# A change to a kernel

A Trainium2 kernel in raw Bass. Each change is traced through the code before it is run; then its result is given, and at the end why.

## The inputs

From the reference program:

~~~python
D_MODEL = 1024
BATCH = 1
SEQ = 512
DEPTH = 1
CHUNK = 64
EPS = 1e-6
A_HEADS = 8
A_HEAD_DIM = 64
A_WIDTH = A_HEADS * A_HEAD_DIM
A_LEFT_CHUNKS = 8
A_MAX_REL = 128
B_HEADS = 8
B_KEY_DIM = 64
B_VAL_DIM = 64
B_KWIDTH = B_HEADS * B_KEY_DIM
B_VWIDTH = B_HEADS * B_VAL_DIM
C_HEADS = 8
C_Q_RANK = 256
C_KV_RANK = 128
C_NOPE = 64
C_ROPE = 32
C_V = 64
C_WIDTH = C_HEADS * C_V
C_QBLOCK = 128
ROPE_BASE = 10000.0
N_BRANCH = 3
BRANCH_WIDTH = 512
D_FF = 4 * D_MODEL
IN_SPLIT_SIZES = (A_WIDTH, A_WIDTH, A_WIDTH,
                  B_KWIDTH, B_KWIDTH, B_VWIDTH, B_VWIDTH,
                  C_Q_RANK, C_KV_RANK, C_ROPE,
                  N_BRANCH * D_MODEL)
IN_COLS = sum(IN_SPLIT_SIZES)
DEPTH_2 = 2
HEAD_DIM = 64
N_FOX_HEADS = D_MODEL // (2 * HEAD_DIM)
N_RET_HEADS = D_MODEL // (2 * HEAD_DIM)
FOX_WIDTH = N_FOX_HEADS * HEAD_DIM
RET_WIDTH = N_RET_HEADS * HEAD_DIM
MIX_WIDTH = FOX_WIDTH + RET_WIDTH
D_FF_2 = -(-8 * D_MODEL // (3 * 128)) * 128
CONV_WIDTH = 3
def setup_inputs(seed=0):
    out = dict(first_inputs(seed))
    for name, value in second_inputs(seed + 1).items():
        if name != "x":
            out[name + "_2"] = value
    return out
def setup_inputs(seed=0):
    import zlib
    import numpy as np
    out = dict(_drawn_inputs(seed))
    spreads = {}
    factors = {'rel_bias': 8.766,
     'mla_q_norm_g': 7.885,
     'mla_kv_norm_g': 6.112,
     'forget_bias_2': 25.696,
     'conv_b_2': 8.0,
     'ple_norm_w_2': 5.489,
     'hgrn_norm_g': 6.527}
    for name, (base, spread) in spreads.items():
        noise = np.random.default_rng([zlib.crc32(name.encode()), seed]).standard_normal(out[name].shape)
        drawn = base * np.exp(spread * noise) if base else spread * noise
        out[name] = __import__('jax').numpy.asarray(drawn.astype(out[name].dtype))
    for name, factor in factors.items():
        out[name] = (out[name] * factor).astype(out[name].dtype)
    return out
~~~

## The kernel

This version passes the check below. Parts that the changes do not touch are left out, as marked.

~~~python
import numpy as np
import concourse.bass as bass
from concourse import mybir
F32 = mybir.dt.float32
F32R = mybir.dt.float32r
U32 = mybir.dt.uint32
I32 = mybir.dt.int32
ALU = mybir.AluOpType
ACT = mybir.ActivationFunctionType
AX = mybir.AxisListType
P = 128
T = 512
D = 1024
KD = D // P
# ... lines 15 to 21 left out
LAYERS = 2
# ... lines 23 to 39 left out
N_PANELS = N_BLOCK1 + LAYERS * PER_LAYER
# ... lines 41 to 45 left out
for _name, _n in [("one", 1), ("eps", 1), ("gn_eps", 1), ("inv_freq", 1), ("mix_g", KD), ("ffn_g", KD), ("q_g", 2), ("kv_g", 1),
                  ("hgrn_g", 1), ("lb", PAIRS), ("mid_g", KD), ("final_g", KD), ("mid_attn", KD), ("attn_w", LAYERS * KD), ("ffn_w", LAYERS * KD),
                  ("ple_w", LAYERS * KD), ("f_bias", LAYERS), ("conv_b", LAYERS * FT2), ("conv_w", LAYERS * FT2 * 3)]:
# ... lines 49 to 51 left out
def build(nc, dram, out):
# ... lines 53 to 72 left out
    probs = sb("probs", [P, 2, T])
# ... lines 74 to 138 left out
    def attn_tiles(l):
        return (y_hi, y_lo, 4) if l else (act_hi, act_lo, 0)
# ... lines 141 to 146 left out
    def S(name, start=0):
# ... lines 148 to 180 left out
    with block as blk:
        @blk.sync
        def _(sp):
# ... lines 184 to 223 left out
            for l in range(LAYERS):
# ... lines 225 to 234 left out
        def _(pe):
# ... lines 236 to 578 left out
            for l in range(LAYERS):
                layer = l * PER_LAYER
                attn_in, attn_base = attn_tiles(l)[0:2], attn_tiles(l)[2]
# ... lines 582 to 684 left out
        def _(act):
# ... lines 686 to 735 left out
            def norm_tile(r, k, odd, gains, i0=0, dst=(act_hi, act_lo, 0)):
                norm_high(r, k, gains, i0, dst)
                norm_square(r, k, odd)
# ... lines 739 to 951 left out
            split_ahead(0, 0, N_O, 8, lambda k, odd: norm_tile(1, k, odd, "ffn_g"))
            three_more(0, 0, N_FF)
            norm_factor(1)
            def hidden_chunk(i, last, skip=0):
# ... lines 956 to 964 left out
                split_ahead(i * 8, i * 16, N_FF + 8, 8, lambda k, odd: norm_tile(2, k, odd, "mid_attn") if last else None)
# ... lines 966 to 972 left out
            for l in range(LAYERS):
# ... lines 974 to 1000 left out
                                act.dma_start(swapped[l][j][to:to + HD // 2, :], wab[at:at + HD // 2, p + (r_query, r_key)[j], :]
                                              ).then_inc(S(f"r_swap{j}"), 16)
                    def weights(qt):
                        if qt < 4:
                            high(half + p * 2, full + p * 4, N_BLOCK1 + O_R + LOOK + qt)
                    softmax_pair(pair + 8, weights, gates_r, -1.0)
                for p in range(PAIRS):
                    pair_f(p)
                act.wait_ge(gemm_done, full + panel_done(N_BLOCK1 + O_O - 1))
                for p in range(1, PAIRS):
                    act.dma_start(decay_tile[p][:, :, :], dram["decay"][p]).then_inc(S(f"decay_loaded{p}"), 16)
                for j in range(2):
                    high(half, full, N_BLOCK1 + O_O + LOOK + j)
                for p in range(PAIRS):
                    in_place(ACT.Silu, "r_g", "r_gsilu", l * 4 + p, wb[:, p + 4, :])
                ln_exp_table()
                for p in range(PAIRS):
                    act.wait_ge(S("r_pv"), l * 4 + (p + 1))
                    nc.scalar.copy(wa[:, p, :], ret_out[p % 2][:, :])
                    nc.scalar.activation(square_r(p), ret_out[p % 2][:, :], ACT.Square).then_inc(S("r_sq"), 1)
                for p in range(PAIRS):
                    act.wait_ge(S("r_var"), l * 4 + (p + 1))
                    factor(square_r(p), ret_bank[p], 1.0, "gn_eps").then_inc(S("r_rstd"), 1)
                for j in range(KD):
                    if j < KD - 2:
                        high(half, full, N_BLOCK1 + O_O + LOOK + 2 + j)
                    norm_tile(l * 3 + 3, j, j % 2, "ffn_w", l * KD)
                three_more(half, full, N_BLOCK1 + O_FFN[0])
                norm_factor(l * 3 + 3)
                act.dma_start(wv[:, 0:2, :], dram["p"][l]).then_inc(S("e_loaded"), 16)
                done = 0
                for ch, count in enumerate(CHUNKS2):
                    first = N_BLOCK1 + O_FFN[ch]
                    def two_tiles(i, skip=0):
                        for j in range(4):
                            if j >= skip:
                                high(half + i * 2, full + i * 4, first + LOOK + j)
                            if j % 2:
                                act.wait_ge(S("h_conv"), l * FT2 + i * 2 + (done + j // 2 + 1))
                                nc.scalar.activation(probs_t[:, 1, :], probs_t[:, 0, :],
                                                     ACT.Gelu).then_inc(S("h_gelu"), 1)
                                high_of_tile("h", l * FT2 + i * 2 + (done + j // 2), y_hi[:, i * 2 + j // 2, :],
                                             probs[:, 0, :])
                    if ch == 0:
                        two_tiles(0, 3)
                    with act.Fori(1 if ch == 0 else 0, count // 2) as i:
                        two_tiles(i)
                    if ch == 2:
                        ln_exp_table()
                    split_ahead(half, full, first + 2 * count, 8, None if ch < 2 else
                                lambda k, odd: norm_tile(l * 3 + 4, k, odd, "ple_w", l * KD))
                    if ch == 0:
                        act.wait_ge(S("e_loaded"), l * 16 + 16)
                        for k in range(2):
                            nc.scalar.copy(y_hi[:, 8 + k, :], wv[:, k, :]).then_inc(S("e_hi"), 1)
                    done += count
                for m in range(KD):
                    if m % 3 == 0:
                        high(half, full, N_BLOCK1 + O_PLE + LOOK + m // 3)
                    if m in (2, 5, 7):
                        act.wait_ge(gemm_done, full + panel_done(N_BLOCK1 + O_PLE + m // 3))
                    else:
                        act.wait_ge(S("e_done"), l * 5 + (1, 2, 0, 3, 4, 0, 5)[m])
                    settle(act)
                    nc.scalar.copy(wa[:, m, :], acc[:, ple_bank[m], :]).then_inc(S("e_free"), 1)
                    if m == 6:
                        act.drain().then_inc(acc_free, 2)
                act.drain().then_inc(acc_free, 1)
                three_more(half, full, N_BLOCK1 + O_GATE)
                norm_factor(l * 3 + 4)
                def last_norm(j):
                    act.wait_ge(S("norm_x"), 8 * KD - KD + j + 1)
                    settle(act)
                    if j < 6:
                        nc.scalar.activation(wb[:, j, :], x[:, j, :], ACT.Copy, scale=par("final_g", j)
                                             ).then_inc(S("norm_hi"), 1)
                    if j < KD - 1:
                        act.wait_ge(S("norm_added", 2), 8 * KD + j + 1)
                    square = probs_t[:, j % 2, :] if j < 5 else last_squares[j - 5]
                    nc.scalar.activation(square, x[:, j, :], ACT.Square).then_inc(S("norm_sq"), 1)
# ... lines 1081 to 1086 stand in the diff
                    if j == KD - 2 and l + 1 < LAYERS:
# ... lines 1088 to 1094 stand in the diff
                        high(half, full, N_BLOCK1 + PER_LAYER + LOOK + j)
                    norm_factor(l * 3 + 5)
                else:
                    last_norm(KD - 1)
            act.wait_ge(S("norm_sum"), 9)
            nc.scalar.activation(rstd[:, :], sc[:, 0, :], ACT.Ln, bias=par("eps"), scale=1.0 / D)
            act.drain()
            nc.scalar.activation(last_rstd, rstd[:, :], ACT.Exp, scale=-0.5).then_inc(S("norm_rstd"), 1)
            nc.scalar.activation(rstd[:, :], rstd[:, :], ACT.Exp, scale=-0.5).then_inc(S("last_rstd"), 1)
            for ready, i, k in (("out_ready", 2, 3), ("out_ready", 4, 5), ("out_ready_too", 2, 1), ("out_ready", 6, 7)):
                act.wait_ge(S(ready), i)
                act.dma_start(out[k * P:(k + 1) * P, :], wb[:, k, :]).then_inc(S("out_stored"), 16)
            act.wait_ge(S("out_stored"), 16 * KD)
        @blk.vector
        def _(dve):
            v = nc.vector
            dve.wait_ge(started, 1)
            def each(layer, first, count, body):
                fours = count // 4 if count >= 8 else 0
                if fours:
                    with dve.Fori(0, fours) as i:
                        for j in range(4):
                            body(layer + i * 4 + (first + j), (first + j) % 4, i * 4 + j)
                for j in range(4 * fours, count):
                    body(layer + (first + j), (first + j) % 4, j)
            def evacuate(layer, first, count, dst_of, signal=None):
                def one(n, slot, i):
                    dve.wait_ge(gemm_done, panel_done(n))
                    v.tensor_tensor(dst_of(i), acc[:, slot, :], rstd[:, :], ALU.mult).then_inc(acc_free, 1)
                    if signal:
                        dve.drain().then_inc(S(signal), 1)
                each(layer, first, count, one)
            def add_to_x(layer, first, normed=None):
                def one(n, slot, i):
                    dve.wait_ge(gemm_done, panel_done(n))
                    v.tensor_tensor(x[:, i, :], x[:, i, :], acc[:, slot, :], ALU.add).then_inc(acc_free, 1)
                    if normed:
                        dve.drain().then_inc(S("norm_x"), 1)
                        norm_tile(normed[0], i, slot % 2 ^ first % 2, *normed[1:])
                if normed:
                    norm_start(normed[0] == 2)
                each(layer, first, 8, one)
                if normed:
                    norm_end()
            def low_of_tile(name, k, src, hi, lo):
                dve.wait_ge(S(name + "_hi"), k + 1)
                v.tensor_tensor(lo, src, hi, ALU.subtract).then_inc(S(name + "_split"), 1)
                dve.drain()
            def norm_start(both=False):
                v.memset(probs[:, 0:2 if both else 1, :], 0.0)
                dve.drain()
            def norm_low(r, k, gains, i0=0, dst=(act_hi, act_lo, 0)):
                dve.wait_ge(S("norm_hi"), r * 8 + k + 1)
                hi, lo = (half[:, dst[2] + k, :] for half in dst[0:2])
                v.scalar_tensor_tensor(lo, x[:, k, :], par(gains, i0 + k), hi,
                                       ALU.mult, ALU.subtract).then_inc(S("norm_split"), 1)
            def norm_add(r, k, odd):
                dve.wait_ge(S("norm_sq"), r * 8 + k + 1)
                last = v.tensor_tensor(probs[:, 0, :], probs[:, 0, :], probs_t[:, odd, :], ALU.add)
                if r == 2:
                    last = v.tensor_tensor(probs[:, 1, :], probs[:, 1, :], mid_squares[odd], ALU.add)
                last.then_inc(S("norm_added", 2), 1)
            def norm_tile(r, k, odd, gains, i0=0, dst=(act_hi, act_lo, 0)):
                if gains:
                    norm_low(r, k, gains, i0, dst)
                norm_add(r, k, odd)
            def norm_end():
                dve.drain().then_inc(S("norm_total"), 1)
            def split_here(src, tile, done):
                v.tensor_copy(y_hi[:, tile, :], src)
                dve.drain()
                v.tensor_tensor(y_lo[:, tile, :], src, y_hi[:, tile, :], ALU.subtract).then_inc(S(done), 1)
            def copy_values(name, pair, bank):
                dve.wait_ge(S(name + "_vt"), pair + 1)
                v.tensor_copy(vcur[:, :, :], bank.rearrange("p (t f) -> p t f", f=P)).then_inc(S(name + "_v"), 1)
            def guest(n, slot, dst, signal=None):
                dve.wait_ge(gemm_done, panel_done(n))
                v.tensor_tensor(dst, acc[:, slot, :], rstd[:, :], ALU.mult).then_inc(acc_free, 1)
                dve.drain()
                if signal:
# ... lines 1175 to 1232 left out
            for k in range(KD):
# ... lines 1234 to 1237 left out
                norm_low(0, k, "mix_g")
            for k in range(KD):
                norm_add(0, k, k % 2)
# ... lines 1241 to 1244 left out
            gains = [params[:, PARAMS[name][0]:PARAMS[name][0] + KD] for name in ("mid_attn", "mid_g", "attn_w")]
# ... lines 1246 to 1346 left out
            def pair_b(p, last):
# ... lines 1348 to 1353 left out
                def collect(n):
# ... lines 1355 to 1359 left out
                    elif h < P:
                        mask = masks[:, n - 3, :].bitcast(U32).rearrange("p (o b h) -> p o b h", o=1, h=h)
                    for hh in range(2):
# ... lines 1363 to 1365 left out
                        elif h == 256:
                            last = v.tensor_copy(s_256[:, hh, :, :], bank.rearrange("p (i q) -> p i q", i=2))
                        elif h == P:
# ... lines 1369 to 1529 left out
            for l in range(LAYERS):
# ... lines 1531 to 1613 left out
                for p in range(PAIRS):
                    pair_f(p)
                def decayed(p):
                    pair = l * 4 + p
                    dve.wait_ge(S("r_vt"), pair + 1)
                    heads = value_bank.rearrange("p (h f) -> p h f", f=HD)
                    v.tensor_reduce(head_sums[:, :, 0], heads, AX.X, ALU.add, negate=True)
                    dve.drain()
                    v.scalar_tensor_tensor(v_ret[p % 2].rearrange("p t (h f) -> p (t h) f", f=HD),
                                           head_sums[:, :, :].broadcast_to([P, 2 * TT, HD]), 1.0 / HD, heads,
                                           ALU.mult, ALU.add).then_inc(S("r_v"), 1)
                    dve.wait_ge(S(f"decay_loaded{p}"), l * 16 + 16)
                    for u in range(8):
                        jt, hh = divmod(u, 2)
                        w = T - jt * P
                        dve.wait_ge(S("r_s"), pair * 8 + (u + 1))
                        v.tensor_tensor(s_ret[p % 2][hh][:, s_off[jt]:s_off[jt] + w], lev_bank[u % 4][:, 0:w],
                                        decay_tile[p][:, hh, 0:w], ALU.mult).then_inc(S("r_sfree", 4), 1)
                    dve.drain().then_inc(S("r_st", 1), 1)
                for p in range(PAIRS):
                    decayed(p)
                dve.wait_ge(S("r_gsilu"), l * 4 + 4)
                for p in range(PAIRS):
                    dve.wait_ge(S("r_sq"), l * 4 + (p + 1))
                    v.tensor_tensor(wb[:, p + 4, :], wb[:, p + 4, :], wa[:, p, :], ALU.mult)
                dve.drain()
                for p in range(PAIRS):
                    o = wa[:, p, :]
                    dve.wait_ge(S("r_rstd"), l * 4 + (p + 1))
                    v.tensor_tensor(o, wb[:, p + 4, :], square_r(p), ALU.mult)
                    dve.drain()
                    split_here(o, p + 4, "r_y")
                    dve.drain()
                add_to_x(layer, N_BLOCK1 + O_O, (l * 3 + 3, "ffn_w", l * KD))
                dve.wait_ge(S("norm_rstd"), l * 3 + 4)
                settle(dve)
                v.memset(padded[:, 0:2], 0.0)
                done = 0
                for ch, tiles in enumerate(CHUNKS2):
                    first = N_BLOCK1 + O_FFN[ch]
                    with dve.Fori(0, tiles // 2) as i:
                        for j in range(2):
                            n = layer + i * 4 + (first + 2 * j)
                            slot = (first + 2 * j) % 4
                            tile = l * FT2 + i * 2 + (done + j)
                            y_tile = i * 2 + j
                            conv = probs_t[:, 0, :]
                            dve.wait_ge(gemm_done, panel_done(n))
                            v.tensor_tensor(padded[:, 2:T + 2], acc[:, slot, :], rstd[:, :], ALU.mult).then_inc(acc_free, 1)
                            dve.drain()
                            v.tensor_scalar(conv, padded[:, 0:T], par("conv_w", tile * 3), par("conv_b", tile),
                                            ALU.mult, ALU.add)
                            dve.drain()
                            v.scalar_tensor_tensor(conv, padded[:, 1:T + 1], par("conv_w", tile * 3 + 1), conv,
                                                   ALU.mult, ALU.add)
                            dve.drain()
                            v.scalar_tensor_tensor(conv, padded[:, 2:T + 2], par("conv_w", tile * 3 + 2), conv,
                                                   ALU.mult, ALU.add).then_inc(S("h_conv"), 1)
                            dve.wait_ge(S("h_gelu"), tile + 1)
                            v.tensor_tensor(probs_t[:, 1, :], probs_t[:, 1, :], rstd[:, :], ALU.mult)
                            dve.drain()
                            dve.wait_ge(gemm_done, panel_done(n + 1))
                            v.tensor_tensor(probs[:, 0, :], acc[:, (slot + 1) % 4, :], probs_t[:, 1, :],
                                            ALU.mult).then_inc(acc_free, 1)
                            dve.drain().then_inc(S("h_h"), 1)
                            low_of_tile("h", tile, probs[:, 0, :], y_hi[:, y_tile, :], y_lo[:, y_tile, :])
                    add_to_x(layer, first + 2 * tiles, (l * 3 + 4, "ple_w", l * KD) if ch == 2 else None)
                    if ch == 0:
                        for k in range(2):
                            dve.wait_ge(S("e_hi"), l * 2 + (k + 1))
                            v.tensor_tensor(y_lo[:, 8 + k, :], wv[:, k, :], y_hi[:, 8 + k, :],
                                            ALU.subtract).then_inc(S("e_split"), 1)
                    done += tiles
                dve.wait_ge(S("norm_rstd"), l * 3 + 5)
                settle(dve)
                dve.wait_ge(S("e_free"), l * 8 + 8)
                settle(dve)
                norm_start()
                def gate_panel(j):
                    guest(layer + (N_BLOCK1 + O_GATE + j), (O_GATE + j) % 4, wb[:, j, :], "e_g")
# ... lines 1694 to 1711 stand in the diff
                        norm_add(8, j - 1, (j - 1) % 2)
                if l + 1 < LAYERS:
                    norm_end()
            dve.wait_ge(S("norm_rstd"), 9)
            for k in range(2, KD):
                if k < 6:
                    last = v.tensor_tensor(wb[:, k, :], wb[:, k, :], last_rstd, ALU.mult)
                else:
                    last = v.scalar_tensor_tensor(wb[:, k, :], x[:, k, :], par("final_g", k), last_rstd,
                                                  ALU.mult, ALU.mult)
                last.then_inc(S("out_ready"), 1)
        @blk.gpsimd
        def _(pool):
            for name, start in starts.items():
                pool.sem_inc(sems[name], start)
            pool.sem_inc(started, 1)
            def low(n, slot, width=1024, start=0, stop=None):
                pool.wait_ge(hi_done, n + 1)
                stop = stop or width
                for at in range(start, stop, 256):
                    cut = slice(at, at + 256)
                    last = nc.gpsimd.tensor_tensor(w_lo[:, slot, cut], raw[:, slot % 2, cut], w_hi[:, slot, cut],
                                                   ALU.subtract)
                if stop == width:
                    last.then_inc(lo_done, 1)
                return last
            def lows(first, count, widths=(1024,) * 4):
                with pool.Fori(0, count // 4) as i:
                    for j in range(4):
                        low(i * 4 + (first + j), (first + j) % 4, widths[(first + j) % 4])
                for n in range(first + count // 4 * 4, first + count):
                    low(n, n % 4, widths[n % 4])
            def forget_low(n):
                slot = n % 4
                high = w_hi[:, slot, :].rearrange("p (k m) -> p k m", m=P)[:, :, FL_LOW:FL_LOW + HEADS]
                full = raw[:, slot % 2, :].rearrange("p (k m) -> p k m", m=P)[:, :, FL_LOW:FL_LOW + HEADS]
                pool.wait_ge(hi_done, n + 1)
                nc.gpsimd.tensor_tensor(high, full, high, ALU.subtract).then_inc(lo_done, 1)
            pool.wait_ge(S("first_lo"), 2)
            pool.nop().then_inc(lo_done, 1)
            low(1, 1, 1024, 0, 512).then_inc(S("second_lo"), 1)
            low(1, 1, 1024, 512)
            for n in range(2, 4):
                low(n, n % 4)
            lows(4, N_MA + LOOK - 4)
            LOW_PARTS = {3: (0, 512, 0, 256), 4: (0, 512, 256, 512), 5: (1, 512, 0, 256), 6: (1, 512, 256, 512),
                         7: (2, 1024, 0, 512), 8: (2, 1024, 512, 1024), 9: (3, 1024, 0, 512)}
            for p in range(PAIRS):
                pool.wait_ge(S("b_cum_wide"), p + 1)
                for n in range(1, n_levels):
                    if n == 3:
                        pool.wait_ge(S("b_cum"), p + 1)
                    h = LEVELS[n]
                    cum = cums[:, {256: 2, 128: 1}.get(h, 0), :]
                    cum_key = key_256[:, :] if h >= P else qcur[:, 0, :]
                    (e0, e1), (c0, c1), k0 = halves(exponent_tile(n), h), halves(cum, h), halves(cum_key, h)[0]
                    mid = c0[:, :, h - 1:h].broadcast_to([P, T // (2 * h), h])
                    pool.wait_ge(S("b_x", 1), p * 9 + (max(n - 2, 0) + 1))
                    settle(pool)
                    nc.gpsimd.tensor_tensor(e0, mid, k0, ALU.subtract)
                    if h < HD:
                        nc.gpsimd.tensor_tensor(e1, c1, mid, ALU.subtract)
                    pool.drain().then_inc(S("b_d"), 1)
                    for part in {4: (3, 4), 6: (5, 6), 9: (7, 8, 9)}.get(n, ()):
                        j, width, start, stop = LOW_PARTS[part]
                        m = p * 4 + N_MA + LOOK + j
                        low(m, m % 4, width, start, stop)
                    if n < 3 and p:
                        m = p * 4 + N_MA + LOOK - 1
                        low(m, m % 4, 1024, 256 + n * 256, 512 + n * 256)
            m = N_C + LOOK - 1
            low(m, m % 4, 1024, 512)
            for n in range(N_C + LOOK, N_MB):
                low(n, n % 4, 1024 if n <= N_UP else 512)
            lows(N_MB, N_O - N_MB, (1024, 1024, 512, 512))
            lows(N_O, N_BLOCK1 - N_O)
            for l in range(LAYERS):
                forget_low(N_BLOCK1 + l * PER_LAYER)
                lows(N_BLOCK1 + l * PER_LAYER + 1, PER_LAYER - 1)
            pool.wait_ge(S("last_rstd"), 1)
# ... lines 1792 to 1839 left out
def lay_out(a):
# ... lines 1841 to 1860 left out
    for l in range(LAYERS):
# ... lines 1862 to 1890 left out
    arrays["p"] = f(a["p_2"])[:, 0].transpose(0, 2, 1).reshape(LAYERS, 2, P, T).transpose(0, 2, 1, 3)
    arrays["positions"] = f(a["positions"])[0]
    one = np.ones((P, 1), np.float32)
    bias8 = np.zeros((P, LAYERS), np.float32)
    bias8[:HEADS] = f(a["forget_bias_2"]).T
    conv_w = f(a["conv_w_2"]).reshape(LAYERS, 3, FT2, P).transpose(3, 0, 2, 1).reshape(P, -1)
    parts = {"one": one, "eps": one * np.float32(EPS), "gn_eps": one * np.float32(GN_EPS), "inv_freq": inv_freq,
# ... lines 1898 to 1900 left out
             "mid_g": columns(f(a["final_norm_g"])), "final_g": columns(f(a["final_norm_w_2"])), "mid_attn": np.zeros((P, KD), np.float32), "attn_w": columns(f(a["attn_norm_w_2"])),
# ... lines 1902 to 1919 left out
~~~

## The check

Each version is built for the chip and then run in the instruction-level simulator with its race detector on. The run must end, and the outputs must be finite and agree with the reference within bounds. A version can fail by a data race, a semaphore race, a deadlock, NaN or inf, wrong values, a read of memory that it has not written, or a refusal by the build. The simulator fills memory that was never written with NaN and refuses most reads of bytes that still belong to an earlier tile.

## Change 1, to the kernel above

~~~diff
--- before.py
+++ after.py
@@ -1081,6 +1081,8 @@
                 for j in range(KD):
                     if 0 < j < KD - 2 and (l + 1 < LAYERS or LOOK + 2 + j < KD):
                         high(half, full, N_BLOCK1 + O_GATE + LOOK + 2 + j)
+                    if l + 1 == LAYERS and j == KD - 1:
+                        last_norm(j - 1)
                     in_place(ACT.Sigmoid, "e_g", "e_gate", l * 8 + j, wb[:, j, :])
                     if j == KD - 1:
                         ln_exp_table()
@@ -1088,7 +1090,7 @@
                         high(half, full, N_BLOCK1 + PER_LAYER + LOOK)
                     if l + 1 < LAYERS:
                         norm_tile(l * 3 + 5, j, j % 2, "attn_w", l * KD + KD, attn_tiles(l + 1))
-                    elif j:
+                    elif 0 < j < KD - 1:
                         last_norm(j - 1)
                 if l + 1 < LAYERS:
                     for j in range(1, 3):
@@ -1694,18 +1696,21 @@
                 gate_panel(0)
                 for j in range(KD):
                     gate = wb[:, j, :]
-                    if l + 1 == LAYERS and j == KD - 2:
-                        gate_panel(j + 1)
                     dve.wait_ge(S("e_gate"), l * 8 + (j + 1))
                     settle(dve)
                     v.tensor_tensor(gate, gate, wa[:, j, :], ALU.mult)
                     dve.drain()
                     v.tensor_tensor(x[:, j, :], x[:, j, :], gate, ALU.add)
                     dve.drain().then_inc(S("norm_x"), 1)
-                    if j < KD - 2:
+                    if j < KD - 2 or l + 1 == LAYERS and j == KD - 2:
                         gate_panel(j + 1)
                     if l + 1 < LAYERS:
-                        norm_tile(l * 3 + 5, j, j % 2, "attn_w", l * KD + KD, attn_tiles(l + 1))
+                        if j == KD - 1:
+                            norm_add(l * 3 + 5, j - 1, (j - 1) % 2)
+                            dve.drain()
+                        norm_low(l * 3 + 5, j, "attn_w", l * KD + KD, attn_tiles(l + 1))
+                        if j != KD - 2:
+                            norm_add(l * 3 + 5, j, j % 2)
                         if j == KD - 2:
                             gate_panel(j + 1)
                     elif 0 < j < 6:
~~~

### Trace

1. Hunks in order.
 - ACT, first: for `l == 1`, `j == 7`, `last_norm(6)` is emitted before `in_place(ACT.Sigmoid, "e_g", "e_gate", ...)` of tile 7. Touches `x[:, 6, :]`, `last_squares[1]`, `norm_x`, `norm_added`, `norm_sq`.
 - ACT, second: `elif j:` becomes `elif 0 < j < KD - 1:`, so `last_norm(6)` is not emitted a second time.
 - DVE, last layer: `gate_panel(7)` moves from before the `e_gate` wait of j = 6 to after the `norm_x` increment of j = 6. Touches `wb[:, 7, :]`, one `acc` slot, `acc_free`, `e_g`.
 - DVE, layer 0: `norm_tile` is split into `norm_low` and `norm_add`. The add of tile 6 moves from trip 6 to trip 7, after the x update, with a drain behind it. Touches `probs[:, 0, :]`, `probs_t`, `norm_added`.

2. Is each call still made exactly once? With l = 1, ACT trips 1 to 6 emit `last_norm(0)` to `last_norm(5)`, trip 7 emits `last_norm(6)` early, and the `else` after the loop emits `last_norm(7)`: eight in tile order. On DVE, `gate_panel(0)` stands before the loop. In layer 1, trips 0 to 6 emit panels 1 to 7. In layer 0, trips 0 to 5 emit panels 1 to 6 and `if j == KD - 2` emits panel 7. Layer 0 adds run 0 to 5 in trips 0 to 5, none in trip 6, then 6 and 7 in trip 7. All counts hold at eight. In `j < KD - 2 or l + 1 == LAYERS and j == KD - 2` the `and` binds first, as these counts need.

3. Can the last layer deadlock at the swapped pair? ACT trip 6 does Sigmoid 6 (`e_g` at 15, from `gate_panel(6)` in DVE trip 5) and then `last_norm(5)`. ACT trip 7 now waits `norm_x >= 8 * 8 - 8 + 7 = 63`. DVE trip 6 waits `e_gate >= 15`, which Sigmoid 6 supplies, updates x tile 6, and `dve.drain().then_inc(S("norm_x"), 1)` makes 63. That no longer needs panel 7.
 ACT's second wait is `norm_added >= 64 + 6 + 1 = 71`. With a start of 2, that needs 69 adds: 64 from the eight earlier rounds plus tiles 0 to 4 of round 8. The DVE line `norm_add(8, j - 1, (j - 1) % 2)` under `elif 0 < j < 6` performs add 4 in trip 5, so 71 is reached before trip 6. ACT passes, then meets Sigmoid 7, which needs `e_g` at 16. DVE emits panel 7 straight after `norm_x` without waiting for ACT's square. DVE trip 7 then waits `e_gate` at 16. The chain has no cycle.

4. Do the earlier adds in that round still get their squares? Add 4 in trip 5 needs `norm_sq >= 69`, the square from `last_norm(4)` in ACT trip 5, after Sigmoid 5. That square needs `norm_x` 61 from DVE trip 4 and `norm_added` 69, or add 2, from DVE trip 3. `gate_panel(6)` precedes add 4 in trip 5 and waits only for PE's gemm. None of these moved.

5. Does moving panel 7 hold PE? `guest` waits `gemm_done`, multiplies the `acc` slot by `rstd`, and increments `acc_free`. Panel 7 is the last gate panel of the last layer. The same engine still consumes panels 0 to 7 in order, each slot being `(O_GATE + j) % 4`, so no slot is taken out of turn. Later PE work is the final sum, which needs squares 6 and 7. Square 6 does not depend on panel 7, and square 7 needs panel 7, whose gemm DVE awaits before freeing its slot. The PE lines are left out; no printed wait reverses that.

6. Does the earlier square write bytes still in use? `last_norm(6)` used to follow `e_g` at 16, hence PE's last gate gemm. Now it may overlap that gemm and `gate_panel(7)`. It reads `x[:, 6, :]`, completed by the drain behind `norm_x` 63; DVE trip 7 writes `x[:, 7, :]` only. `gate_panel(7)` writes `wb[:, 7, :]`, whereas `last_norm(6)` writes no `wb` because its copy is guarded by `j < 6`. The destination is `last_squares[1]`, whose definition is left out. Two printed facts bear on it. The wait `if j < KD - 1: act.wait_ge(S("norm_added", 2), ...)` is kept for tile 6, and at 71 it proves add 4, the last reader of `probs_t[:, 0, :]`, is done; this fits a destination of released square storage. Also, in the old order `last_norm(6)` could overlap DVE's trip 7, so it was already disjoint from `wa[:, 7, :]` and `wb[:, 7, :]`. No printed line puts it in a PE operand. The identity itself remains unseen.

7. Is the activation table right? Square 6 now runs between Sigmoid 6 and Sigmoid 7 and ahead of `ln_exp_table()`. Squares 0 to 5 are likewise issued among the Sigmoids. The Trainium skill says cheap functions appear in every set as filler and that the back end loads a set before any activation that needs it. Square 7 remains after `ln_exp_table()`, as do the final Ln and Exp. The change is in timing, not value.

8. Layer 0, round r = 5: does delaying add 6 starve ACT? After trip 5, adds 0 to 5 give `norm_added = 2 + 40 + 6 = 48`. The body of `norm_square` is left out; by the form in `last_norm`, square 7 needs `5 * 8 + 7 + 1 = 48`, already met, and it reuses `probs_t[:, 1, :]`, last read by add 5. DVE trip 6 needs `norm_hi` 47 for `norm_low(6)`, which ACT's trip 6 supplies, then runs panel 7. ACT trip 7 does Sigmoid 7 and DVE trip 7 passes `e_gate` 8.
 DVE then increments `norm_x` and calls `norm_add(5, 6, 0)`, waiting `norm_sq >= 47`, the square of ACT trip 6. Only afterwards does `norm_low(7)` wait `norm_hi >= 48`. Even a square 7 that wanted add 6 would find it issued before DVE waits for tile 7. No cycle in either case.

9. Is the accumulation into `probs[:, 0, :]` ordered? The Trainium skill says a VectorE pipeline flush does not make a same-engine read-after-write safe. Add 5 in trip 5 is followed by trip 6's explicit drains before add 6. Between adds 6 and 7 the change puts `dve.drain()`. `norm_end` drains after add 7 and raises `norm_total`. The operand parities are `(7 - 1) % 2 = 0` for add 6 and 1 for add 7, matching ACT's `norm_tile(..., j, j % 2, ...)`. Could square 7 overwrite what add 6 reads? It goes to the other half, so no.

10. Are `norm_low(6)` and panel 7 safe side by side? `norm_low(6)` reads x tile 6 after `norm_x`'s drain and writes `y_lo` tile 4 + 6. `gate_panel(7)` writes `wb[:, 7, :]`, then drains. Distinct tensors and tiles; `norm_split` order stays 0 to 7.

11. Semaphore ownership: `norm_added`, `norm_x` and `e_g` are raised here only by DVE, `norm_sq` and `e_gate` only by ACT, each in the former tile order and total. No wait gains a second source.

12. Forecast: no operand shape or space changes, and both swapped chains close with exact counts, 63 and 71 in layer 1, 47 and 48 in layer 0. The riskiest new access is the early write of `last_squares[1]`; the retained `norm_added` wait of 71 is the line that orders it behind the last add. What remains is its unseen storage. A pass is expected, with a data race as the lesser possibility.

Verdict before the run: it passes the check (chance of passing: 86 in 100).

### Result

The version passed the check.

## Why change 1 passed

A near version failed with a data race:

~~~text
RaceCondition: Single-core race (core 0)
READ(probs) without proper synchronization with prior op WRITE(probs) which is DVE instruction #1351, but this READ is only synchronized with DVE instructions through #1350.
Prior Instruction I-16192 : DVE TensorTensor wait:S[norm_sq]>=47 out=[dt.float32@probs_set:[[1024, 128], [1, 512]]] in=[dt.float32@probs_set:[[1024, 128], [1, 512]], dt.float32@probs_t_set:[[1024, 128], [1, 512]]] op=AluOpType.add  update:S[norm_added]++1
[cut]
~~~

From that version to this one:

~~~diff
--- before.py
+++ after.py
@@ -1708,4 +1708,5 @@
                         if j == KD - 1:
                             norm_add(l * 3 + 5, j - 1, (j - 1) % 2)
+                            dve.drain()
                         norm_low(l * 3 + 5, j, "attn_w", l * KD + KD, attn_tiles(l + 1))
                         if j != KD - 2:
~~~

The weakest place is layer 0, trip 7. Before the change each `norm_add` came one trip after the last, and each trip holds at least two `dve.drain()` calls: after the gate product and with the `norm_x` increment (`guest` adds another where a panel is taken). The change moves add 6 into trip 7, so adds 6 and 7 both update `probs[:, 0, :]` in one trip with only `norm_low` between them. The new `dve.drain()` after `norm_add(l * 3 + 5, j - 1, (j - 1) % 2)` restores the order.

The near version lacks only that line. Its message names a DVE add waiting `norm_sq` >= 47, and 5 * 8 + 6 + 1 = 47, so the unordered write is add 6. The reader is cut off; it is likely add 7, which reads the same accumulator. Its wait for `norm_sq` 48 concerns ACT's square, not add 6.

The rule comes from the message: a read must be synchronized with the earlier write even on one engine. The Trainium skill agrees that VectorE program order does not make a read-after-write safe, but reports that one intervening op removed the staleness it measured. `norm_low` is such an op, so harm on a chip from the near version is unclear and not run.

In the last layer, 63 for `norm_x` and 71 for `norm_added` are both reached before panel 7 is needed.

The trace in hindsight. Step 9 decided it: between adds 6 and 7 "the change puts `dve.drain()`", exactly the line whose absence produced the race. Recounted: 56 + 7 = 63; 2 + 64 + 5 = 71; 2 + 40 + 6 = 48; 5 * 8 + 6 + 1 = 47.

The last step ranked the early write of `last_squares[1]` as the riskiest access; the near version's failure shows the adjacent adds were the sharper one. Step 6 rested on the left-out definition of `last_squares`, step 8 on the left-out body of `norm_square`, and step 5 on left-out PE lines. The pass settles those doubts for the checker only; the chip was not run.

To carry over. When a change brings two updates of one accumulator on VectorE into the same loop trip, check which drain or wait stood between them before and whether one still does; a different instruction in between does not satisfy this checker.
